# A change to a kernel

A Trainium2 kernel in raw Bass. Each change is traced through the code before it is run; then its result is given, and at the end why.

## The inputs

From the reference program:

~~~python
D_MODEL = 1024
BATCH = 1
SEQ = 512
DEPTH = 1
DEC_BATCH = 8
DEC_SEQ = 8
PAST_LEN = 4096
PAGE_SIZE = 128
POOL_WIDTH = D_MODEL // 2
POOL_WINDOWS = (2, 4, 8, 16)
N_POOL_GROUPS = len(POOL_WINDOWS)
POOL_GROUP = POOL_WIDTH // N_POOL_GROUPS
POOL_HIST = max(POOL_WINDOWS) - 1
N_HEADS = 8
HEAD_DIM = 64
ATTN_WIDTH = N_HEADS * HEAD_DIM
MOBA_BLOCK = 256
MOBA_TOPK = 3
Q_BLOCK = 128
ATTN_SCALE = HEAD_DIM ** -0.5
MIX_IN = POOL_WIDTH + 3 * ATTN_WIDTH
MIX_WIDTH = POOL_WIDTH + ATTN_WIDTH
N_GROUPS = 4
EXPERTS_PER_GROUP = 8
N_EXPERTS = N_GROUPS * EXPERTS_PER_GROUP
EXPERT_TOPK = 2
D_FF_EXPERT = D_MODEL // 2
ROW_BLOCK = 128
EPS = 1e-6
kernel_name = 'hymba_pool_moba_hmoe_step'
_drawn_inputs = setup_inputs
def setup_inputs(seed: int = 0) -> dict:
    key = jax.random.key(seed)
    ks = jax.random.split(key, 32)
    f32 = jnp.float32
    D = D_MODEL
    n_pages = PAST_LEN // PAGE_SIZE
    n_used = DEC_BATCH * n_pages
    n_phys = n_used + max(1, n_used // 4)
    def nrm(k, shape, scale):
        return jax.random.normal(k, shape, f32) * scale
    return {
        'x_prompt': nrm(ks[0], (BATCH, SEQ, D), 1.0),
        'x_sample': nrm(ks[1], (DEC_BATCH, DEC_SEQ, D), 1.0),
        'cache_k': nrm(ks[2], (DEPTH, n_phys, PAGE_SIZE, N_HEADS, HEAD_DIM), 1.0),
        'cache_v': nrm(ks[3], (DEPTH, n_phys, PAGE_SIZE, N_HEADS, HEAD_DIM), 1.0),
        'state_pool': nrm(ks[4], (DEPTH, DEC_BATCH, POOL_HIST, POOL_WIDTH), 1.0),
        'page_table': jax.random.permutation(ks[5], n_phys)[:n_used].reshape(DEC_BATCH, n_pages).astype(jnp.int32),
        'c_prompt': nrm(ks[6], (BATCH, D), 1.0),
        'c_sample': nrm(ks[7], (DEC_BATCH, D), 1.0),
        'w_ada': nrm(ks[8], (DEPTH, D, 6 * D), 0.5 * D ** -0.5),
        'b_ada': nrm(ks[9], (DEPTH, 6 * D), 0.01),
        'g_attn_norm': 1.0 + nrm(ks[10], (DEPTH, D), 0.02),
        'w_in': nrm(ks[11], (DEPTH, D, MIX_IN), D ** -0.5),
        'g_q': 1.0 + nrm(ks[12], (DEPTH, HEAD_DIM), 0.02),
        'g_k': 1.0 + nrm(ks[13], (DEPTH, HEAD_DIM), 0.02),
        'w_pool': nrm(ks[14], (DEPTH, N_POOL_GROUPS, POOL_GROUP, POOL_GROUP), POOL_GROUP ** -0.5),
        'pool_scale': 1.0 + nrm(ks[15], (DEPTH, POOL_WIDTH), 0.02),
        'w_out': nrm(ks[16], (DEPTH, MIX_WIDTH, D), MIX_WIDTH ** -0.5),
        'g_ffn_norm': 1.0 + nrm(ks[17], (DEPTH, D), 0.02),
        'w_group': nrm(ks[18], (DEPTH, D, N_GROUPS), D ** -0.5),
        'b_group': nrm(ks[19], (DEPTH, N_GROUPS), 0.01),
        'w_expert': nrm(ks[20], (DEPTH, D, N_EXPERTS), D ** -0.5),
        'b_expert': nrm(ks[21], (DEPTH, N_EXPERTS), 0.01),
        'w_gate': nrm(ks[22], (DEPTH, N_EXPERTS, D, D_FF_EXPERT), D ** -0.5),
        'w_up': nrm(ks[23], (DEPTH, N_EXPERTS, D, D_FF_EXPERT), D ** -0.5),
        'w_down': nrm(ks[24], (DEPTH, N_EXPERTS, D_FF_EXPERT, D), D_FF_EXPERT ** -0.5),
    }
def setup_inputs(seed=0):
    import zlib
    import numpy as np
    out = dict(_drawn_inputs(seed))
    spreads = {}
    factors = {'cache_v': 3.164,
     'b_ada': 3.716,
     'g_attn_norm': 2.992,
     'g_q': 8.0,
     'g_k': 2.809,
     'pool_scale': 8.0,
     'g_ffn_norm': 5.665,
     'b_group': 8.0,
     'b_expert': 31.433}
    for name, (base, spread) in spreads.items():
        noise = np.random.default_rng([zlib.crc32(name.encode()), seed]).standard_normal(out[name].shape)
        drawn = base * np.exp(spread * noise) if base else spread * noise
        out[name] = jnp.asarray(drawn.astype(out[name].dtype))
    for name, factor in factors.items():
        out[name] = (out[name] * factor).astype(out[name].dtype)
    return out
~~~

## The kernel

This version passes the check below. Parts that the changes do not touch are left out, as marked.

~~~python
import concourse.bass as bass
from concourse import mybir
from contextlib import ExitStack
import numpy as np
D = 1024
NP, NB, NQ = 512, 8, 8
NS = NB * NQ
NT = NP + NS
KT = D // 128
NSEQ = 1 + NB
PW, AW, HD, NH = 512, 512, 64, 8
HIST = 15
PAST, PAGE, BLK, TOPK = 4096, 128, 256, 3
NBLK = PAST // BLK
CH = 512
NCH = PAST // CH
PPC = CH // PAGE
NE, FF = 32, 512
RB = 64
MAXBLK = NE + 2 * NT // RB
NOV = MAXBLK - NE
TT = (NT + 127) // 128
# ... lines 23 to 25 left out
U = 4096
US = HIST + NQ
KVS = 6
UW = HIST + NP + NB * US
def const_layout():
    at, out = 0, {}
    for name, width in (("ident", 128), ("sel", NSEQ), ("heads", 128), ("before", 128), ("causal", NP),
                        ("jbias", BLK), ("blockoff", NBLK), ("newbias", NB // 2 * NS), ("iota", 64),
# ... lines 34 to 38 left out
def build_kernel(nc, d, o):
# ... lines 40 to 43 left out
    with ctx:
# ... lines 45 to 48 left out
        ring = sb("ring", [128, 6 * U])
        wbuf = sb("wbuf", [128, U])
        xP = wbuf[:, :].rearrange("p (k t) -> p k t", k=KT)
        uxr = sb("uxr", [128, 4 * UW])
        uX = uxr[:, :].rearrange("p (g t) -> p g t", g=4)
        rstd = uxr[:, 0:NT]
        xS = uxr[:, NT:NT + KT * NS].rearrange("p (k t) -> p k t", k=KT)
        hP, hS = sb("hP", [128, KT, NP]), sb("hS", [128, KT, NS])
# ... lines 57 to 59 left out
        qS, kS = sb("qS", [128, 4, NS]), sb("kS", [128, 4, NS])
        vS = sb("vS", [128, AW])
        modT = sb("modT", [128, 6 * KT, NSEQ])
        big = sb("big", [128, PAST + 128 + 33 * 64])
        L = big[:, 0:PAST + 128]
# ... lines 65 to 71 left out
        C = {n: cst[:, a:a + w] for n, (a, w) in CL.items()}
# ... lines 73 to 91 left out
        wrt = uxr[:, 1536:1536 + KT * 64].rearrange("p (k n) -> p k n", k=KT)
        brt = uxr[:, 2048:2084]
        zr, halves = uxr[:, 2176:2176 + NT], uxr[:, 2176 + NT:2212 + NT]
# ... lines 95 to 106 left out
        sumS, rS = kP[:, 1, 0:NS], kP[:, 1, NS:2 * NS]
        rms2 = sb("rms2", [128, 4])
        zst = [big[:, i * 512:(i + 1) * 512] for i in range(2)]
        B = [ctx.enter_context(nc.psum_tensor(f"bank{i}", [128, 512], f32)) for i in range(8)]
        h2d = nc.dram_tensor("h2d", (2 * NT, 512), f32, kind="Internal").ap()
        y2 = nc.dram_tensor("y2", (4 * NT, 512), f32, kind="Internal").ap()
        s = {n: sem(n) for n in (
            "small", "x_in", "filled", "wpool_in", "zeroed", "silu", "ada_part", "ada_copied", "ada_cols",
            "ada_done", "squared", "sums", "rooted", "h_scaled", "h_ready", "zP", "zS", "zS_copied", "zS_turned", "zP_out", "zS_out",
            "placed", "tails_staged", "hsq", "hsum", "hroot", "normed", "pooled", "ypool", "ypool_out",
            "q_staged", "new_scored", "new_out", "kv_used", "s_out", "g_summed", "exp_bias", "probs", "turned", "turned_out",
            "newT", "newT_out", "o_sum", "rinv_ready", "o_scaled", "oT", "oT_out", "x_back", "xP_back",
            "p_scores", "p_logits", "p_neg", "p_exp", "p_prob", "p_turned", "p_turned_out", "p_out", "p_valued", "p_stored",
            "wo_full0", "wo_full1", "mixP", "mixS", "mixS_copied", "mixS_turned", "res1", "res1S", "squared2",
# ... lines 121 to 127 stand in the diff
        kv_full = [sem(f"kv_full{i}") for i in range(KVS)]
        gathered = [sem(f"gathered{i}") for i in range(2)]
        y_back = [sem(f"y_back{i}") for i in range(TT)]
        y_scat = [sem(f"y_scattered{i}") for i in range(2)]
        e_full = [[sem(f"e_full{p}{i}") for i in range(3)] for p in range(2)]
        slot = [ring[:, i * U:(i + 1) * U].rearrange("p (k n) -> p k n", k=KT) for i in range(6)]
        win_slot = (4, 5, 2, 3)
        def kv_region(x):
            r_ = x % KVS
            if r_ < 4 or x >= 4 * NCH * 2:
                return ring[:, r_ * 2048:(r_ + 1) * 2048]
# ... lines 139 to 143 left out
        wo = [ring[:, i * U:(i + 1) * U].rearrange("p (k n) -> p k n", k=4) for i in (4, 3)]
        eslot = [[ring[:, i * U:(i + 1) * U] for i in three] for three in ((1, 2, 0), (5, 3, 4))]
        def chain(eng, sm, start=0):
            n = [0]
            def then(ins):
                n[0] += 1
                ins.then_inc(sm, 1)
                eng.wait_ge(sm, start + n[0])
            return then, n
        pPT = [[ring[:, 5 * U + 512 * (2 * i + h):5 * U + 512 * (2 * i + h + 1)].rearrange("p (t q) -> p t q", t=4)
                for h in range(2)] for i in range(2)]
        plog = [[ring[:, 5 * U + 2048 + 512 * (2 * i + h):5 * U + 2048 + 512 * (2 * i + h + 1)] for h in range(2)]
                for i in range(2)]
        pst = uxr[:, 2800:2812]
# ... lines 158 to 160 left out
        at = [0]
# ... lines 162 to 179 left out
        wts = sb("wts", [128, 2, TT])
# ... lines 181 to 208 left out
        gs = [mo(256) for _ in range(2)]
        aa = [mo(256) for _ in range(2)]
        aT = [mo(256) for _ in range(2)]
        Yo = [mo(512) for _ in range(2)]
        gix = [topi[:, i:i + 1] for i in range(2)]
# ... lines 214 to 226 stand in the diff
                skip_runtime_bounds_check_because="a page table names pages of the pool")[1]
        uxs = uX[:, :, HIST + NP:UW].rearrange("p g (b t) -> p g b t", b=NB)
        late_load = (10, 19, 24, 28, 37, 41)
        late_slot = (4, 4, 5, 4, 5, 4)
        late_nth = (2, 3, 2, 4, 3, 5)
# ... lines 232 to 236 left out
        def _(sp):
# ... lines 238 to 242 left out
            sp.dma_start(wbuf[:, :], d["xP"]).then_inc(s["x_in"], 16)
            sp.dma_start(uxr[:, NT:NT + KT * NS], d["xS"]).then_inc(s["x_in"], 16)
            w_ada, w_in = d["w_ada"], d["w_in"]
            for u in range(4):
                sp.dma_start(ring[:, u * U:(u + 1) * U], w_ada[u]).then_inc(slot_full[u], 16)
            for u in range(2):
                sp.dma_start(ring[:, (4 + u) * U:(5 + u) * U], w_in[u]).then_inc(slot_full[4 + u], 16)
            sp.dma_start(big[:, 5640:5640 + 4 * NB * HIST], d["hist"]).then_inc(s["filled"], 16)
            for u in (2, 3):
                sp.wait_ge(s["ada_part"], u + 1)
                sp.dma_start(ring[:, u * U:(u + 1) * U], w_in[u]).then_inc(slot_full[u], 16)
            sp.wait_ge(s["small"], 64)
            def late_ada(x):
# ... lines 256 to 263 left out
                sp.dma_start(ring[:, i * U:(i + 1) * U], w_ada[4 + j]).then_inc(slot_full[i], 16)
            def pair_loads(pr):
                for y in range(4 * NCH):
# ... lines 267 to 283 left out
                    if x == 21:
                        sp.wait_ge(s["tails_staged"], 5)
                        sp.dma_start(o["poolS"], tails).then_inc(s["stored"], 16)
                    if x == 66:
                        sp.wait_ge(s["normed"], 10)
                        sp.dma_start(ring[:, 4 * U:5 * U], d["w_out"][0]).then_inc(s["wo_full0"], 16)
                    if x == 68:
                        sp.dma_start(wbuf[:, :], d["xP"]).then_inc(s["xP_back"], 16)
                    if x == 74:
                        sp.wait_ge(s["ypool_out"], 4)
                        sp.dma_start(uxr[:, NT:NT + KT * NS], d["xS"]).then_inc(s["x_back"], 16)
                        sp.dma_start(uxr[:, 1536:1536 + KT * 64], d["w_route"]).then_inc(s["x_back"], 16)
                        sp.dma_start(brt, d["b_route"]).then_inc(s["x_back"], 16)
                    if x == 84:
                        sp.dma_start(o["kT"].rearrange("(j p) t -> p j t", p=128)[:, :, 0:NP], kP[:, :, :]).then_inc(s["stored"], 16)
                    if x == 88:
                        sp.wait_ge(s["zP_out"], 16)
                        sp.dma_start(o["v"][0:NP, :].rearrange("(r p) n -> p r n", p=128), vP[:, :, :]).then_inc(s["stored"], 16)
                    if x == 96:
                        sp.dma_start(ring[:, 3 * U:4 * U], d["w_out"][1]).then_inc(s["wo_full1"], 16)
# ... lines 304 to 306 left out
            def load_expert(e, p, blk=None):
                for i, w in enumerate((wg, wu, wd)):
                    if blk is not None:
                        sp.wait_ge(s[("gate_done", "gate_up", "down")[i]], blk + 1)
                    sp.dma_start(eslot[p][i], w[ds(e, 1), :, :].rearrange("a q n -> (a q) n")).then_inc(e_full[p][i], 16)
            sp.wait_ge(s["p_stored"], 16)
            sp.dma_start(ring[:, 5 * U:6 * U], w_ada[10]).then_inc(slot_full[5], 16)
# ... lines 314 to 318 left out
            sp.dma_start(ring[:, 3 * U:4 * U], w_ada[11]).then_inc(slot_full[3], 16)
# ... lines 320 to 330 left out
            sp.wait_ge(s["count_ready"], 1)
            n_pair = sp.value_load(nint[0:1, 0:1], min_val=NE // 2, max_val=MAXBLK // 2)
            with sp.Fori(0, n_pair - (NE // 2 - 1)) as i:
                for p in range(2):
                    e = sp.value_load(nint[0:1, ds(1 + 2 * i + p, 1)], min_val=0, max_val=NE - 1)
                    load_expert(e, p, 2 * i + (NE + p - 4))
# ... lines 337 to 354 stand in the diff
            sp.sem_inc(s["settle"], 1)
            sp.wait_ge(s["stored"], (5 + TT) * 16)
        @block.gpsimd
        def _(pool):
# ... lines 359 to 393 left out
            for k in range(KT):
                pool.wait_ge(s["h_scaled2"], k + 1)
                pool.tensor_scalar(hP[:, k, :], hP[:, k, :], modT[:, 3 * KT + k, 0:1], None, ALU.add).then_inc(s["h2_ready"], 1)
            pool.wait_ge(s["mixS"], 1)
            pool.tensor_scalar(spread_last[:, 0:64], C["iota"], 2.0, C["half"], ALU.mult, ALU.add).then_inc(s["placed"], 1)
            pool.wait_ge(s["placed"], 5)
            for j in range(NT // 64):
                pool.tensor_scalar(count2[:, 64 * j:64 * j + 64], spread_last[:, 0:64], 128.0 * j + 2, None, ALU.add)\
                    .then_inc(s["placed"], 1)
            pool.wait_ge(s["count_ready"], 1)
            n_last = pool.value_load(nint[0:1, 3 + NOV:4 + NOV], min_val=NE // 2 - 1, max_val=MAXBLK // 2 - 1)
# ... lines 405 to 408 left out
            def stage(dst, column, at):
                pool.sem_inc(s["settle"], 1)
                pool.tensor_copy(dst, column).then_inc(s["list_staged"], 1)
                pool.wait_ge(s["list_staged"], at)
            pool.memset(Xg[0], 0.0).then_inc(s["list_cleared"], 1)
            pool.memset(Xg[1], 0.0).then_inc(s["list_cleared"], 1)
            pool.wait_ge(s["listed_rows"], 1)
            pool.wait_ge(s["list_cleared"], 2)
            for n in range(3):
                if n == 2:
                    pool.wait_ge(s["x_turned"], 1)
# ... lines 420 to 423 left out
            def pool_expert(i, p, last):
# ... lines 425 to 427 left out
                pool.wait_ge(s["x_turned"], 2 * i + p + 2)
# ... lines 429 to 437 left out
                pool.indirect_dma_start(y2, bass.IndirectOffsetOnAxis(six[p][:, :], 0), Yo[p], None,
# ... lines 439 to 441 left out
            with pool.Fori(0, n_last) as i:
                for p in range(2):
                    pool_expert(i, p, False)
            pool.tensor_copy(last_two[:, 0:1], tblS[:, 0, ds(2 * n_last + 1, 1)]).then_inc(s["last_spread"], 1)
            pool.tensor_copy(last_two[:, 1:2], wtab[:, ds(2 * n_last + 1, 1)]).then_inc(s["last_spread"], 1)
            pool_expert(n_last, 0, False)
            pool_expert(n_last, 1, True)
        def norm_roots(act, sq_s, sum_s, root_s):
            for k in range(KT):
                act.activation(sq[:, k, 0:NP], xP[:, k, :], ACT.Square)
                act.activation(sq[:, k, NP:NT], xS[:, k, :], ACT.Square).then_inc(sq_s, 1)
            act.wait_ge(sum_s, 2)
            act.activation(rstd[:, 0:NP], B[4][:, :], ACT.Sqrt, scale=1.0 / D, bias=C["eps"])
            act.activation(rstd[:, NP:NT], B[5][:, 0:NS], ACT.Sqrt, scale=1.0 / D, bias=C["eps"]).then_inc(root_s, 1)
        def norm_shift(act, scaled_s, ready_s, shift):
            for k in range(KT):
                act.wait_ge(scaled_s, k + 2)
                act.activation(hP[:, k, :], hP[:, k, :], ACT.Identity, bias=modT[:, shift * KT + k, 0:1])\
                    .then_inc(ready_s, 1)
        def norm_pe(pe, sq_s, sum_s):
            for k in range(KT):
                pe.wait_ge(sq_s, k + 1)
                p_ = pe.matmul(B[4][:, :], ones[:, :], sq[:, k, 0:NP], start=k == 0, stop=k == KT - 1)
                s_ = pe.matmul(B[5][:, 0:NS], ones[:, :], sq[:, k, NP:NT], start=k == 0, stop=k == KT - 1)
# ... lines 466 to 511 left out
        def _(act):
# ... lines 513 to 517 left out
            for u in range(4):
                act.wait_ge(s["ada_part"], u + 1)
                act.activation((part[:, :], part2)[u % 2], B[u % 2][:, :], ACT.Copy).then_inc(s["ada_copied"], 1)
            norm_shift(act, s["h_scaled"], s["h_ready"], 0)
            act.wait_ge(s["zP"], 1)
            act.activation(uX[:, 0, HIST:HIST + NP], B[7][:, :], ACT.Copy).then_inc(s["zP_out"], 1)
# ... lines 524 to 538 left out
            act.activation(uX[:, 1, HIST:HIST + NP], B[4][:, :], ACT.Copy).then_inc(s["zP_out"], 1)
            def act_pair(pr, point):
                act.wait_ge(s["o_sum"], pr + 1)
                for c in range(NCH):
# ... lines 543 to 546 left out
                    for n in range(2):
                        ins = act.activation(unused[2 * (c % 4) + n], B[c % 2][:, BLK * n:BLK * (n + 1)], ACT.Copy,
                                             accum_out=gsum[:, 2 * c + n:2 * c + n + 1])
                    ins.then_inc(s["g_summed"], 1)
                    point(32 * pr + 2 * c + 1)
                act.wait_ge(s["exp_bias"], pr + 1)
                def turned_out(g):
# ... lines 554 to 556 left out
                    act.activation(PT[g % 3], B[g % 2][:, :], ACT.Copy).then_inc(s["turned_out"], 1)
# ... lines 558 to 571 left out
                act.activation(PTn, B[2][:, 128:256], ACT.Copy).then_inc(s["newT_out"], 1)
# ... lines 573 to 576 left out
                act.activation(On, B[4][:, 0:256], ACT.Copy, scale=rinv).then_inc(s["o_scaled"], 1)
# ... lines 578 to 580 left out
                for h in range(2):
                    act.activation(mS[64 * h:64 * h + 64, 4:8, 2 * NQ * pr:2 * NQ * (pr + 1)].rearrange("p j (s q) -> p j s q", s=2),
                                   oT[64 * h:64 * h + 64, :, :, NQ * h:NQ * h + NQ], ACT.Copy).then_inc(s["oT_out"], 1)
            def projected_out(x):
                if x == 0:
                    head_root(1)
                if x == 4:
                    act.wait_ge(s["normed"], 2)
                    act.dma_start(o["kT"].rearrange("(j p) t -> p j t", p=128)[:, :, NP:NT], kS[:, :, :]).then_inc(s["stored"], 16)
                    act.dma_start(o["v"][NP:NT, :], vS[0:NS, :]).then_inc(s["stored"], 16)
                if x in late_at:
                    j = late_at[x]
                    act.wait_ge(s["ada_part"], 5 + j)
                    for h in range(2):
                        act.activation(late_parts[h], B[7][:, 256 * h:256 * h + 256], ACT.Copy).then_inc(s["ada_copied"], 1)
                for i in root_at.get(x, ()):
                    head_root(i)
                if x in square_at:
                    if 2 in square_at[x]:
                        act.wait_ge(s["pooled"], 4)
                        act.wait_ge(s["stored"], 3 * 16)
# ... lines 602 to 607 left out
                if x - 1 in ypool_at:
                    g = ypool_at[x - 1]
                    act.wait_ge(s["ypool"], g + 1)
                    act.activation(mP[:, g, :], B[5 + g % 2][:, :], ACT.Copy, scale=pscale[:, g:g + 1])
                    act.activation(mS[:, g, :], B[7 - 4 * (g % 2)][:, 0:NS], ACT.Copy, scale=pscale[:, g:g + 1])\
                        .then_inc(s["ypool_out"], 1)
                if x - 1 in z_at:
# ... lines 615 to 619 left out
                    act.activation(dst, zbank[m][:, :], ACT.Copy).then_inc(s["zP_out"], 1)
                    if (i, m) == (3, 3):
                        act.dma_start(wpool, d["w_pool"].rearrange("g p n -> p g n")).then_inc(s["wpool_in"], 16)
            def turned_out_p(f):
                e, h = divmod(f, 2)
# ... lines 625 to 628 left out
                act.activation(pPT[e % 2][h][:, 0:i + 1, :], B[7][:, 0:128 * (i + 1)].rearrange("p (t q) -> p t q", q=128),
                               ACT.Copy).then_inc(s["p_turned_out"], 1)
            def prompt_out(g):
                if g in step_at:
# ... lines 633 to 637 left out
                    if x % 2 == 0 and 0 <= x // 2 - 2 < 16:
# ... lines 639 to 641 left out
                        act.activation(mP[:, 4 + j, 128 * i:128 * i + 128], B[3][:, 128:256], ACT.Copy).then_inc(s["p_stored"], 1)
# ... lines 643 to 650 left out
                if g in square2_at:
# ... lines 652 to 655 left out
                    act.activation(sqt[m % 2], xP[:, m, :], ACT.Square).then_inc(s["squared2"], 1)
                if g == 122:
                    act.wait_ge(s["sums2"], 1)
                    act.activation(rms2[:, :], B[2][:, 0:4], ACT.Sqrt, scale=1.0 / D, bias=C["eps"]).then_inc(s["rooted2"], 1)
# ... lines 660 to 666 left out
            act.activation(zoS, B[7][:, :], ACT.Copy).then_inc(s["mixS_copied"], 1)
            act.wait_ge(s["res1S"], 2)
            act.wait_ge(s["stored"], 5 * 16)
            act.activation(sqS, xS, ACT.Square).then_inc(s["sqS_done"], 1)
            act.wait_ge(s["route_parts"], 1)
            act.activation(zr[:, 0:NP], B[6][:, :], ACT.Copy).then_inc(s["route_copied"], 1)
            act.wait_ge(s["sumS_out"], 1)
            act.activation(rS, B[2][:, NS:2 * NS], ACT.Sqrt, scale=1.0 / D, bias=C["eps"]).then_inc(s["rootS"], 1)
            act.wait_ge(s["routeS"], 1)
            act.activation(zr[:, NP:NT], B[7][:, 0:NS], ACT.Copy).then_inc(s["routeS_copied"], 1)
            def tok_out(t):
                r = min(128, NT - 128 * (t // 2))
                act.wait_ge(s["h2_turn"], t + 1)
                act.activation(h2tok[0:r, t // 2, 512 * (t % 2):512 * (t % 2) + 512], B[t % 2][0:r, :], ACT.Copy)\
# ... lines 681 to 694 left out
            for j, halves_ in ((6, late_parts), (7, last_parts)):
                act.wait_ge(s["ada_part"], 5 + j)
                for h in range(2):
                    act.activation(halves_[h], (B[6], B[2])[j - 6][:, 256 * h:256 * h + 256], ACT.Copy).then_inc(s["ada_copied"], 1)
            act.wait_ge(s["count_ready"], 1)
            n_pair = act.value_load(nint[0:1, 0:1], min_val=NE // 2, max_val=MAXBLK // 2)
            act.wait_ge(s["x_turned"], 1)
            act.activation(XT[0], B[0][:, :], ACT.Copy).then_inc(s["xT_ready"], 1)
            with act.Fori(0, n_pair) as i:
                for p in range(2):
                    act.wait_ge(s["gate_up"], 2 * i + p + 1)
                    act.activation(gs[p], B[1][:, 0:256], ACT.Silu).then_inc(s["silu_ready"], 1)
                    act.wait_ge(s["a_turned"], 2 * i + p + 1)
# ... lines 708 to 720 stand in the diff
            dve.wait_ge(s["small"], 64)
            dve.wait_ge(s["rooted"], 1)
            then(dve.reciprocal(rstd, rstd))
            def ada_add(u, bank):
                dve.wait_ge(s["ada_cols"], u + 1)
                dve.tensor_tensor(modT[:, 4 * u:4 * u + 4, :], bank[:, 0:4 * NSEQ].rearrange("p (c s) -> p c s", s=NSEQ),
# ... lines 727 to 758 left out
            def dve_pair(pr, point):
# ... lines 760 to 762 left out
                for i in range(2):
                    for h in range(2):
                        ins = dve.tensor_scalar(qst[64 * h:64 * h + 64, i, :, 16 * i + NQ * h:16 * i + NQ * h + NQ],
                                                qS[64 * h:64 * h + 64, :, ds(NQ * (2 * pr + i), NQ)], 1.0, None, ALU.mult)
                ins.then_inc(s["q_staged"], 1)
                def new_keys():
                    dve.wait_ge(s["new_scored"], pr + 1)
                    dve.wait_ge(s["newT"], pr + 1)
                    dve.tensor_tensor_reduce(L[:, PAST:PAST + NS], B[3][:, 0:NS], nb[:, ds(pr, 1), :].rearrange("p a t -> p (a t)"),
# ... lines 772 to 774 left out
                else:
                    z_copied(1)
                    dve.tensor_copy(vS[0:NS, :], B[6][0:NS, :]).then_inc(s["zS_out"], 1)
                    dve.tensor_copy(kS[:, :, :], z_turned(1)[:, :, 1, :]).then_inc(s["zS_out"], 1)
                dve.wait_ge(s["turned"], 8 * pr + 1)
                for c in range(NCH):
# ... lines 781 to 787 left out
                    for n in range(2):
                        ins = dve.tensor_tensor_reduce(L[:, CH * c + BLK * n:CH * c + BLK * (n + 1)], B[c % 2][:, BLK * n:BLK * (n + 1)],
                                                       C["jbias"], 1.0, FLOOR, ALU.add, ALU.max, bmax[:, 2 * c + n:2 * c + n + 1])
                    ins.then_inc(s["s_out"], 1)
# ... lines 792 to 889 left out
                    dve.tensor_tensor(spread.rearrange("p (t n) -> p t n", t=4), C["ident"].unsqueeze(1).to_broadcast([128, 4, 128]),
                                      rms2[:, :].unsqueeze(2).to_broadcast([128, 4, 128]), ALU.mult).then_inc(s["rms_spread"], 1)
# ... lines 892 to 903 left out
            then(dve.tensor_tensor(halves, C["ident"][:, 0:36], C["ident"][:, 64:100], ALU.add))
# ... lines 905 to 920 left out
            then(dve.tensor_tensor(hS[:, :, :], hS[:, :, :], rS.unsqueeze(1).to_broadcast([128, KT, NS]), ALU.mult))
            dve.tensor_tensor(h4_, h4_, modT[:, 3 * KT:4 * KT, 1:NSEQ].unsqueeze(3)
                              .to_broadcast([128, KT, NB, NQ]), ALU.add).then_inc(s["h2S_ready"], 1)
            dve.wait_ge(s["stored"], 5 * 16)
# ... lines 925 to 932 left out
            then(dve.tensor_tensor(lg[0:NS, TT - 1, :], B[4][0:NS, (TT - 1) * 36:TT * 36], brt[0:NS, :], ALU.add))
            then(dve.tensor_copy(lg8[:, :, 0:4], lg[:, :, 0:4]))
            for t in range(TT):
                ins = dve.max(gtop[:, t, :], lg8[:, t, :])
            then(ins)
            for t in range(TT):
                ins = dve.max_index(gidx[:, t, :], gtop[:, t, :], lg8[:, t, :])
            then(ins)
# ... lines 941 to 949 left out
            for t in range(TT):
                ins = dve.max(etop[:, t, :], ein[:, t, :])
            then(ins)
            for t in range(TT):
                ins = dve.max_index(eidx[:, t, :], etop[:, t, :], ein[:, t, :])
            then(ins)
# ... lines 956 to 1007 left out
            then(dve.tensor_scalar(ovn[0:1, 0:NOV // 2], C["two"][0:1, 0:NOV // 2], incl[0:1, 31:32], None, ALU.is_lt))
# ... lines 1009 to 1013 left out
            dve.sem_inc(s["count_ready"], 1)
# ... lines 1015 to 1022 left out
            dve.sem_inc(s["listed_rows"], 1)
            dve.wait_ge(s["g_exp"], 1)
            then(dve.tensor_reduce(gw, gexp, AX.X, ALU.add))
            dve.wait_ge(s["g_exp"], 2)
            then(dve.scalar_tensor_tensor(eden, eex, 1.0, gw, ALU.add, ALU.mult))
            then(dve.reciprocal(wts[:, 0, :], eden))
            then(dve.tensor_tensor(wts[:, 1, :], wts[:, 0, :], eex, ALU.mult))
            dve.tensor_tensor(blks[:, :, 2, :].rearrange("p (t k) b -> p t k b", k=2),
# ... lines 1031 to 1036 stand in the diff
            then(dve.tensor_copy(wtab, B[3][:, 0:MAXBLK]))
            n_last = dve.value_load(nint[0:1, 3 + NOV:4 + NOV], min_val=NE // 2 - 1, max_val=MAXBLK // 2 - 1)
            def dve_expert(i, p):
                dve.wait_ge(s["silu_ready"], 2 * i + p + 1)
                dve.tensor_tensor(aa[p], gs[p], B[2][:, 0:256], ALU.mult).then_inc(s["act_ready"], 1)
                dve.wait_ge(s["down"], 2 * i + p + 1)
                dve.wait_ge(y_scat[p], 16 * i + 16)
                dve.tensor_copy(Yo[p], B[4 + p][:, :]).then_inc(s["y_out"], 1)
            with dve.Fori(0, n_last) as i:
                for p in range(2):
                    dve_expert(i, p)
            dve.wait_ge(s["last_spread"], 2)
            dve.wait_ge(s["placed"], 14)
            dve.tensor_scalar(spread_last, count2, last_two[:, 0:1], last_two[:, 1:2], ALU.is_equal, ALU.mult)\
                .then_inc(s["last_spread"], 1)
# ... lines 1052 to 1062 stand in the diff
                    dve.wait_ge(s["final"], need)
                then(dve.tensor_tensor(
                    add, bank.rearrange("p k (b q) -> p k b q", b=NB),
                    modT[:, 5 * KT + 4 * f:5 * KT + 4 * f + 4, 1:NSEQ].unsqueeze(3).to_broadcast([128, 4, NB, NQ]), ALU.mult))
# ... lines 1067 to 1097 stand in the diff
            pe.sem_inc(s["s_out"], 2)
            pe.sem_inc(s["g_summed"], 2)
            pe.sem_inc(s["turned"], 1)
            pe.sem_inc(s["turned_out"], 1)
            pe.sem_inc(s["newT"], 1)
# ... lines 1103 to 1109 left out
            def ada_part(bank, w):
                for k in range(KT):
                    j = k % 4
                    last = pe.matmul(bank[32 * j:32 * j + 32, :], scT[:, NSEQ * k:NSEQ * k + 32], w[:, k, :], start=k < 4, stop=k >= 4)
# ... lines 1114 to 1127 left out
            def pool_tile(m, bank, k):
                return pe.matmul(bank[:, :], slot[4][:, k, 128 * m:128 * m + 128], hP[:, k, :], start=k == 0, stop=k == KT - 1)
# ... lines 1130 to 1141 left out
            def turn_z(n):
                pe.wait_ge(s["zS_copied"], n + 1)
                for c in range(4):
                    last = pe.transpose(B[n][:, 128 * c:128 * c + 128], zst[n][:, 128 * c:128 * c + 128], C["ident"])
# ... lines 1146 to 1169 left out
            def pe_pair(pr, point):
# ... lines 1171 to 1175 left out
                def new_scores():
                    for j in range(4):
                        for i in range(2):
                            last = pe.matmul(B[3][32 * j:32 * j + 32, 0:NS], qst[:, i, j, :], kS[:, j, :], start=i == 0, stop=i == 1)
# ... lines 1180 to 1198 left out
                def values(p, i, rhs, first, final):
                    for j in range(4):
                        last = pe.matmul(B[4][32 * j:32 * j + 32, 128 * i:128 * i + 128], p[:, 32 * j:32 * j + 32],
                                         rhs[:, 128 * j:128 * j + 128], start=first, stop=final)
                    return last
                def chunk_values(g):
                    if g == 0:
                        pe.wait_ge(s["o_scaled"], pr + 1)
                        pe.matmul(B[4][:, 0:256], C["ident"], L[:, PAST + 64:PAST + 128].unsqueeze(1).to_broadcast([128, 4, 64]),
# ... lines 1208 to 1230 left out
                pe.transpose(B[2][:, 128:256], L[:, PAST:PAST + 128], C["ident"]).then_inc(s["newT"], 1)
# ... lines 1232 to 1238 left out
                pe.transpose(B[2][:, 368:496], On[:, 128:256], C["ident"]).then_inc(s["oT"], 1)
# ... lines 1240 to 1388 left out
            for c in range(4):
                last = pe.transpose(B[3][:, 128 * c:128 * c + 128], zoS[:, 128 * c:128 * c + 128], C["ident"])
# ... lines 1391 to 1395 left out
            pe.matmul(B[2][:, NS:2 * NS], ones[:, :], sumS, start=True, stop=True).then_inc(s["sumS_out"], 1)
# ... lines 1397 to 1401 left out
            for k in range(KT):
                h = k % 2
                last = pe.matmul(B[7][64 * h:64 * h + 64, 0:NS], wrt[:, k, :], hS[:, k, :], start=k < 2, stop=k >= KT - 2)
            last.then_inc(s["routeS"], 1)
            pe.wait_ge(s["routeS_copied"], 1)
            pe.matmul(B[4][0:NS, 144:180], zr[:, NP:NT], halves, start=True, stop=True).then_inc(s["route_scoresS"], 1)
            def tok(k, t):
                return hP[:, k, 128 * t:128 * t + 128] if t < 4 else hS[:, k, :]
            def turn_tok(t):
# ... lines 1411 to 1413 left out
                for k in range(4):
                    last = pe.transpose(B[t % 2][0:r, 128 * k:128 * k + 128], tok(4 * (t % 2) + k, t // 2), C["ident"])
# ... lines 1416 to 1422 left out
            def last_columns(j, bank, halves_):
                pe.wait_ge(s["ada_copied"], 4 + 2 * j + 2)
                for i in range(4):
                    last = pe.matmul(bank[:, NSEQ * i:NSEQ * (i + 1)], halves_[i // 2][:, 128 * (i % 2):128 * (i % 2) + 128],
# ... lines 1427 to 1433 left out
            def list_sum(bank, c):
                for x in range(2 * TT):
                    for h in range(2):
                        last = pe.matmul(bank[64 * h:64 * h + 64, 0:MAXBLK], rows[:, x, :], blks[:, x, c, :],
# ... lines 1438 to 1442 left out
            pe.wait_ge(s["count_ready"], 1)
            n_last = pe.value_load(nint[0:1, 3 + NOV:4 + NOV], min_val=NE // 2 - 1, max_val=MAXBLK // 2 - 1)
            pe.wait_ge(s["weights_listed"], 1)
            list_sum(B[3], 2).then_inc(s["weights_summed"], 1)
            def turn_rows(p):
                for c in range(4):
                    last = pe.transpose(B[0][:, 128 * c:128 * c + 128], Xg[p][:, 128 * c:128 * c + 128], C["ident"])
                last.then_inc(s["x_turned"], 1)
# ... lines 1451 to 1453 left out
            def pe_expert(i, p):
                xv = XT[p].rearrange("q (c h r) -> q c h r", c=4, h=2)
                pe.wait_ge(s["xT_ready"], 2 * i + p + 1)
                for w in range(2):
                    pe.wait_ge(e_full[p][w], 16 * i + 16)
                    wv = eslot[p][w].rearrange("q (k n) -> q k n", k=KT)
                    for k in range(KT):
                        h, c = divmod(k, 4)
# ... lines 1462 to 1464 left out
                    if w == 0:
                        last.then_inc(s["gate_done"], 1)
                last.then_inc(s["gate_up"], 1)
                pe.wait_ge(gathered[1 - p], 16 * i + 16 * (p + 1))
                turn_rows(1 - p)
                pe.wait_ge(s["act_ready"], 2 * i + p + 1)
                for c in range(2):
                    last = pe.transpose(B[3][:, 128 * c:128 * c + 128], aa[p][:, 128 * c:128 * c + 128], C["ident"])
                last.then_inc(s["a_turned"], 1)
# ... lines 1474 to 1478 left out
                for k in range(FF // 128):
                    f, c = divmod(k, 2)
# ... lines 1481 to 1483 left out
                last.then_inc(s["down"], 1)
            with pe.Fori(0, n_last) as i:
                for p in range(2):
                    pe_expert(i, p)
# ... lines 1488 to 1519 stand in the diff
    def put(name, a):
        at, w = lay[name]
        c[:a.shape[0], at:at + w] = a.reshape(a.shape[0], -1)
    p = np.arange(128)
    put("ident", np.eye(128))
# ... lines 1525 to 1534 left out
    sb_, si = np.arange(NS) // NQ, np.arange(NS) % NQ
    own = 2 * np.arange(NB // 2)[None] + (p % 32 // (2 * NQ))[:, None]
    ok = (sb_[None, None] == own[:, :, None]) & (si[None, None] <= q[:, :, None])
# ... lines 1538 to 1547 left out
    put("two", np.tile(2 * np.arange(NOV // 2), (128, 1)))
# ... lines 1549 to 1552 left out
def kernel(**inputs):
# ... lines 1554 to 1559 left out
    cols = lambda v: v.reshape(-1, 128).T
    x = _np.concatenate([a["x_prompt"].reshape(NP, D), a["x_sample"].reshape(NS, D)])
# ... lines 1562 to 1569 left out
    arr = {
        "xP": cc(x[:NP].reshape(NP, KT, 128).transpose(2, 1, 0)).reshape(128, -1),
        "xS": cc(x[NP:].reshape(NS, KT, 128).transpose(2, 1, 0)).reshape(128, -1), "cT": cc(c9.T), "consts": constants(), "pages": a["page_table"].reshape(1, -1),
        "gcols": cc(_np.concatenate([cols(a["g_attn_norm"][0]), cols(a["g_ffn_norm"][0]), gq, gk, cols(a["pool_scale"][0]), cols(a["b_ada"][0])], 1)),
# ... lines 1574 to 1581 left out
    outs = {"yT": (D, NT), "kT": (AW, NT), "v": (NT, AW), "poolS": (128, 4 * NSEQ * HIST)}
# ... lines 1583 to 1587 left out
    y, k, v, pl = (_np.asarray(r[f"out_{n}"]) for n in ("yT", "kT", "v", "poolS"))
# ... lines 1589 to 1593 left out
~~~

## The check

Each version is built for the chip and then run in the instruction-level simulator with its race detector on. The run must end, and the outputs must be finite and agree with the reference within bounds. A version can fail by a data race, a semaphore race, a deadlock, NaN or inf, wrong values, a read of memory that it has not written, or a refusal by the build. The simulator fills memory that was never written with NaN and refuses most reads of bytes that still belong to an earlier tile.

## Change 1, to the kernel above

~~~diff
--- before.py
+++ after.py
@@ -121,7 +121,7 @@
             "sq_summed", "sums2", "rooted2", "rms_spread", "rms_out", "sqS_done", "sumS_ready", "sumS_out", "rootS", "h2S_ready",
             "routeS", "routeS_copied", "route_scoresS", "h_scaled2", "h2_ready", "h2_turn",
             "h2_out", "h2_stored", "route_parts", "route_copied", "route_scores", "g_exp_in", "g_exp", "hot", "ranked", "listed", "lists_summed",
-            "listed_rows", "weights_listed", "weights_summed", "last_spread", "list_staged", "list_cleared", "x_turned", "xT_ready", "gate_done", "gate_up", "count_ready", "silu_ready", "act_ready", "a_turned",
+            "listed_rows", "weights_listed", "weights_spread", "weights_summed", "last_spread", "list_staged", "list_cleared", "x_turned", "xT_ready", "gate_done", "gate_up", "count_ready", "silu_ready", "act_ready", "a_turned",
             "aT_ready", "down", "y_out", "weighted", "combined", "c_turned", "final", "stored",
             "dve", "choice", "sum_ready", "pool", "settle")}
         slot_full = [sem(f"slot_full{i}") for i in range(6)]
@@ -214,13 +214,12 @@
         six = [topi[:, 2 + i:3 + i] for i in range(2)]
         spread_last = big[:, 5120:5120 + NT]
         count2 = big[:, 5120 + NT:5120 + 2 * NT]
-        join_bank = [[B[6], B[7]], [B[4], B[5]], [B[2], B[3]], [B[6], B[7]], [B[4], B[5]]]
-        NJ = 10
+        wdiag = uxr[:, 1536:2048].rearrange("p (t k n) -> p t k n", t=2, k=2)
         wtab = big[:, 5120 + 2 * NT:5120 + 2 * NT + MAXBLK]
         last_two = topf[:, 0:2]
         zeros = uxr[:, 0:512]
         yb = [[ring[:, (2 * i + j) * 1024:(2 * i + j + 1) * 1024] for j in range(2)] for i in range(TT)]
-        yc = [ring[:, (2 * TT + i) * 1024:(2 * TT + 1 + i) * 1024] for i in range(2)]
+        yc = [ring[:, (2 * TT + i) * 1024:(2 * TT + 1 + i) * 1024] for i in range(TT - 2)]
         def sp_pages(ap):
             return nc.values_load_multi_w_load_instructions(
                 ap, engines=(mybir.EngineType.SP,), min_val=0, max_val=d["v"].shape[0] - 1,
@@ -337,18 +336,18 @@
             sp.wait_ge(y_scat[0], 16 * n_pair + 16)
             sp.wait_ge(y_scat[1], 16 * n_pair)
             sp.sem_inc(s["settle"], 1)
-            for t in range(TT):
+            for t in (TT - 1, *range(TT - 1)):
                 r = min(128, NT - 128 * t)
                 for k in range(2):
                     a = 2 * (k * NT + 128 * t)
                     sp.dma_start(yb[t][k][0:r, :], y2[a:a + 2 * r, :].rearrange("(p h) n -> p (h n)", h=2))\
                         .then_inc(y_back[t], 16)
             yT = o["yT"].rearrange("(k p) t -> p k t", p=128)
-            for t in range(TT - 1):
-                sp.wait_ge(s["final"], NJ + KT * (t + 1))
-                sp.dma_start(yT[:, :, 128 * t:128 * t + 128], xP[:, :, 128 * t:128 * t + 128]).then_inc(s["stored"], 16)
-            sp.wait_ge(s["final"], NJ + KT * (TT - 1) + 2)
+            sp.wait_ge(s["final"], 2)
             sp.dma_start(yT[:, :, NP:NT], xS[:, :, :]).then_inc(s["stored"], 16)
+            for c in range(4):
+                sp.wait_ge(s["final"], 2 + 2 * (c + 1))
+                sp.dma_start(yT[:, 2 * c:2 * c + 2, 0:NP], xP[:, 2 * c:2 * c + 2, :]).then_inc(s["stored"], 16)
             for p in range(2):
                 sp.sem_inc(s["settle"], 1)
                 sp.wait_ge(gathered[p], 16 * n_pair + 16 * (2 - p))
@@ -708,13 +707,9 @@
                     act.activation(aT[p], B[3][:, 0:256], ACT.Copy).then_inc(s["aT_ready"], 1)
                     act.wait_ge(s["x_turned"], 2 * i + p + 2)
                     act.activation(XT[1 - p], B[0][:, :], ACT.Copy).then_inc(s["xT_ready"], 1)
-            for t in range(TT):
-                r = min(128, NT - 128 * t)
+            for t in range(TT - 2):
                 act.wait_ge(y_back[t], 32)
-                if t >= 2:
-                    act.wait_ge(s["c_turned"], NJ + 2 * t - 2)
-                act.activation(yc[t % 2][0:r, :], yb[t][0][0:r, :], ACT.Copy, scale=wts[0:r, 0, t:t + 1])\
-                    .then_inc(s["weighted"], 1)
+                act.activation(yc[t], yb[t][0], ACT.Copy, scale=wts[:, 0, t:t + 1]).then_inc(s["weighted"], 1)
         @block.vector
         def _(dve):
             then, n = chain(dve, s["dve"])
@@ -1031,6 +1026,10 @@
                               blks[:, :, 0, :].rearrange("p (t k) b -> p t k b", k=2),
                               wts[:, :, :].rearrange("p k t -> p t k").unsqueeze(3).to_broadcast([128, TT, 2, MAXBLK]),
                               ALU.mult).then_inc(s["weights_listed"], 1)
+            for t in range(2):
+                for k in range(2):
+                    ins = dve.tensor_scalar(wdiag[:, t, k, :], C["ident"], wts[:, k, TT - 2 + t:TT - 1 + t], None, ALU.mult)
+            ins.then_inc(s["weights_spread"], 1)
             ada_add(4 + 6, B[6])
             ada_add(4 + 7, B[2])
             dve.wait_ge(s["weights_summed"], 1)
@@ -1052,11 +1051,9 @@
             for p in range(2):
                 dve_expert(n_last, p)
             def combine(t):
-                r = min(128, NT - 128 * t)
                 dve.wait_ge(y_back[t], 32)
                 dve.wait_ge(s["weighted"], t + 1)
-                dve.scalar_tensor_tensor(yc[t % 2][0:r, :], yb[t][1][0:r, :], wts[0:r, 1, t:t + 1], yc[t % 2][0:r, :],
-                                         ALU.mult, ALU.add).then_inc(s["combined"], 1)
+                dve.scalar_tensor_tensor(yc[t], yb[t][1], wts[:, 1, t:t + 1], yc[t], ALU.mult, ALU.add).then_inc(s["combined"], 1)
             def join_sample(f, bank, need):
                 add = part[:, 0:4 * NS].rearrange("p (k b q) -> p k b q", k=4, b=NB)
                 if need is not None:
@@ -1067,31 +1064,16 @@
                 dve.tensor_tensor(xS[:, 4 * f:4 * f + 4, :], xS[:, 4 * f:4 * f + 4, :],
                                   part[:, 0:4 * NS].rearrange("p (k t) -> p k t", k=4), ALU.add).then_inc(s["final"], 1)
             dve.wait_ge(s["ada_done"], 14)
-            for c in range(4):
-                for h in range(2):
-                    k = 4 * h + c
-                    dve.wait_ge(s["c_turned"], 2 * c + h + 1)
-                    dve.scalar_tensor_tensor(xP[:, k, :], join_bank[c][h][:, :], modT[:, 5 * KT + k, 0:1], xP[:, k, :],
-                                             ALU.mult, ALU.add).then_inc(s["final"], 1)
+            combine(0)
+            dve.wait_ge(s["c_turned"], 1)
             for f in range(2):
-                dve.wait_ge(s["c_turned"], NJ - 1 + f)
-                join_sample(f, join_bank[4][f][:, 0:4 * NS].rearrange("p (k t) -> p k t", k=4), NJ - 1 if f else None)
-            dve.wait_ge(s["final"], NJ)
-            combine(0)
-            for t in range(TT):
-                if t < TT - 1:
-                    combine(t + 1)
-                for f in range(2):
-                    dve.wait_ge(s["c_turned"], NJ + 2 * t + f + 1)
-                    bank = B[2 * (t % 2) + f]
-                    if t < TT - 1:
-                        for k in range(4 * f, 4 * f + 4):
-                            x = xP[:, k, 128 * t:128 * t + 128]
-                            dve.scalar_tensor_tensor(x, bank[:, (k % 4) * 128:(k % 4) * 128 + 128], modT[:, 5 * KT + k, 0:1], x,
-                                                     ALU.mult, ALU.add).then_inc(s["final"], 1)
-                    else:
-                        join_sample(f, bank[:, :].rearrange("p (k t) -> p k t", k=4)[:, :, 0:NS],
-                                    NJ + KT * t + f if f else None)
+                join_sample(f, B[6 + f][:, 0:256].rearrange("p (k t) -> p k t", k=4), f or None)
+            for t in range(1, TT - 2):
+                combine(t)
+            for k in range(KT):
+                dve.wait_ge(s["c_turned"], 2 + k)
+                dve.scalar_tensor_tensor(xP[:, k, :], B[k][:, :], modT[:, 5 * KT + k, 0:1], xP[:, k, :],
+                                         ALU.mult, ALU.add).then_inc(s["final"], 1)
         @block.tensor
         def _(pe):
             pe.sem_inc(s["ada_done"], 2)
@@ -1488,32 +1470,41 @@
             for p in range(2):
                 pe_expert(n_last, p)
             pe.wait_ge(s["last_spread"], 3)
+            pe.wait_ge(s["weights_spread"], 1)
+            pe.wait_ge(s["xT_ready"], 2 * n_last + 3)
             pe.wait_ge(s["y_out"], 2 * n_last + 4)
-            for c in range(4):
-                if c == 3:
+            def own(k, cols, a, n):
+                h, c = divmod(k, 4)
+                pe.matmul(B[6 + h if n == NS else k][:, cols:cols + n], Yo[1][64 * h:64 * h + 64, 128 * c:128 * c + 128],
+                          spread_last[64 * h:64 * h + 64, a:a + n], start=True, stop=False)
+            def turn(t, k):
+                pe.matmul(B[k][:, 128 * t:128 * t + 128], yc[t][:, 128 * k:128 * k + 128], C["ident"], start=False, stop=False)
+            def turn_weighted(t, k, bank):
+                r = min(128, NT - 128 * t)
+                for i in range(2):
+                    last = pe.matmul(bank[:, 0:r], yb[t][i][:, 128 * k:128 * k + 128], wdiag[:, t - (TT - 2), i, 0:r],
+                                     start=False, stop=i == 1)
+                return last
+            pe.wait_ge(y_back[TT - 1], 32)
+            for k in range(KT):
+                own(k, NS * (k % 4), NP, NS)
+                last = turn_weighted(TT - 1, k, B[6 + k // 4][:, NS * (k % 4):NS * (k % 4) + NS])
+            last.then_inc(s["c_turned"], 1)
+            for k in range(KT - 2):
+                own(k, 0, 0, NP)
+            for t in range(TT - 2):
+                pe.wait_ge(s["combined"], t + 1)
+                if t == TT - 3:
                     pe.wait_ge(s["final"], 2)
-                for h in range(2):
-                    pe.matmul(join_bank[c][h][:, :], Yo[1][64 * h:64 * h + 64, 128 * c:128 * c + 128],
-                              spread_last[64 * h:64 * h + 64, 0:NP], start=True, stop=True).then_inc(s["c_turned"], 1)
-            pe.wait_ge(s["final"], 4)
-            for c in range(4):
-                for h in range(2):
-                    last = pe.matmul(join_bank[4][h][:, NS * c:NS * c + NS], Yo[1][64 * h:64 * h + 64, 128 * c:128 * c + 128],
-                                     spread_last[64 * h:64 * h + 64, NP:NT], start=True, stop=True)
-                    if c == 3:
-                        last.then_inc(s["c_turned"], 1)
-            for t in range(TT):
-                r = min(128, NT - 128 * t)
-                pe.wait_ge(s["combined"], t + 1)
-                if t == 1:
-                    pe.wait_ge(s["final"], 6)
-                if t >= 2:
-                    pe.wait_ge(s["final"], NJ + KT * (t - 1))
-                for k in range(KT):
-                    last = pe.transpose(B[2 * (t % 2) + k // 4][:, 128 * (k % 4):128 * (k % 4) + r],
-                                        yc[t % 2][0:r, 128 * k:128 * k + 128], C["ident"][0:r, 0:r])
-                    if k % 4 == 3:
-                        last.then_inc(s["c_turned"], 1)
+                    for k in range(KT - 2, KT):
+                        own(k, 0, 0, NP)
+                        for i in range(t):
+                            turn(i, k)
+                for k in range(KT if t == TT - 3 else KT - 2):
+                    turn(t, k)
+            pe.wait_ge(y_back[TT - 2], 32)
+            for k in range(KT):
+                turn_weighted(TT - 2, k, B[k][:, 384:512]).then_inc(s["c_turned"], 1)
 def constants():
     lay, width = const_layout()
     c = np.zeros((128, width), np.float32)
~~~

### Trace

1. The diff, hunk by hunk.
- Names: adds the semaphore `weights_spread`.
- Buffers: drops `join_bank` and `NJ`, adds `wdiag = uxr[:, 1536:2048]`, and grows `yc` from 2 to TT-2 = 3 tiles of ring.
- SP: loads `yb[TT-1]` first; stores xS at `final` 2, then xP in four pairs of k.
- ACT: weights only t = 0, 1, 2, with no reuse wait.
- DVE: writes four `wdiag` blocks; `combine` uses full rows; the joins are reordered and xP is added once per k from B[k].
- PE: `own`, `turn` and `turn_weighted` accumulate into banks 0-7; waits on `weights_spread` and `xT_ready` are added.

2. Sizes. NT = 576, TT = 5. `yb` takes ring columns 0..10239; `yc[0..2]` take 10240..13311 of 24576. `wdiag` is 2*2*128 = 512 columns, which is exactly 1536:2048. The printed semaphore names plus the arrays come to 150, below the 256 on the core, of which some are reserved.

3. Does `yc[2]`, at 12288..13311, hit a live weight? That is ring slot 3, which is `eslot[1][1]`, the up weights of p = 1. SP's wait on `y_scat[0]` says nothing about the last p = 1 block. The writer is ACT, though, and its loop ended with `act.wait_ge(s["gate_up"], 2 * i + p + 1)` at i = n_pair-1, p = 1. `gate_up` sits on the last w = 1 matmul, and the Trainium skill's TensorE page states that matmuls complete in program order. The reads of slot 3 are therefore over, and PE had itself waited for `e_full[1][1]`. `yc[0]` and `yc[1]` lie in slot 2, `eslot[0][1]`, covered by the same wait. No later load follows, because n_pair pairs are all consumed.

4. Is `wdiag` over live bytes? The last printed user of 1536:2048 before it is `wrt`, read last by the `routeS` matmuls. PE then issues the `route_scoresS` product into B[4] columns 144:180, which DVE reads as `B[4][0:NS, (TT - 1) * 36:TT * 36]` before the top-k. The DVE wait itself is in left-out lines, but the data passes that way. `wdiag` comes much later on DVE. `brt` starts at 2048, xS ends at 1088, zr starts at 2176. The home of the `mo` buffers is left out, so an overlap there is neither shown nor excluded.

5. Are the operands of `wdiag` ready? `wts[:, 0, :]` and `wts[:, 1, :]` are both written through `then`, which waits. The slice `wts[:, k, TT - 2 + t:TT - 1 + t]` is column 3 for t = 0 and 4 for t = 1, a [128,1] fp32 pointer scalar. The increment rides on the fourth DVE write, and PE waits `weights_spread` 1 before using any.

6. Sample tile, t = 4, r = 64: does the K = 128 product read bad rows? DMA fills only `yb[4][k][0:64]`, while `turn_weighted` reads `yb[t][i][:, ...]`, all 128 rows. Rows 64..127 at columns 8192..10239 hold old expert weights of slot 2, written and finite, loaded under `e_full[0][1]`, which PE awaited. The moving operand `wdiag[:, 1, i, 0:64]` is ident times a weight, so rows 64..127 are zero there provided the weights in those rows are finite. They are: the existing `blks` product over all 128 rows feeds `list_sum`, where a NaN would already spoil all of `yT`. The contribution is zero.

7. Are the banks free before `own`? B[0] is read last by ACT for XT. ACT makes 1 + 2*n_pair = 2*n_last+3 increments of `xT_ready`, exactly the new wait. B[1] is closed by silu_ready, then act_ready; B[2] by act_ready. B[3] is read into aT by ACT before the XT copy, so the same wait covers it. B[4] and B[5] are covered by `y_out` 2*n_last+4. B[6] and B[7] were the first banks written here before too; the last printed reader of B[6] is `ada_add(4 + 6, B[6])`, ahead of the expert loop on DVE's in-order queue, whose `y_out` PE awaits. B[7]'s last printed reader is ACT's zr copy, and PE waits `routeS_copied` for it.

8. Accumulation, sample banks. k = 0: own writes B[6] 0:64 with start, and two products add with start=False. k = 1: start clears the bits of the whole bank, but columns 0:64 are finished, and data is not cleared. k = 7 is B[7] 192:256. No group is open while another starts, so the has_written rule in the Trainium skill's PSUM page does no damage. DVE's view of 0:256 as k=4, t=64 matches `NS * (k % 4)`.

9. Accumulation, prompt banks. own(k,0,0,512) with start sets all 512 columns of B[k], for k = 0..5. t = 0 and 1 add columns 0:128 and 128:256. At t = 2, after `final` 2, own(6), own(7) and their turns for i = 0, 1 follow; then turn(2,k) for k = 0..7. Last come columns 384:512 from tile 3. Nothing restarts a bank. Could the missing stop on columns 0:384 matter? The same PSUM page says last_mm has no observable effect on hardware.

10. Row tiles: own uses K = 64, and later products K = 128 in the same bank. The 128-row product occupies every row group, including own's, so it is not a disjoint row tile running beside it; each bank sees only one half h.

11. Values. Yo half h, column block c is feature 128*(4h+c), and `divmod(k, 4)` gives that. yc.T times ident puts features on partitions and tokens on columns; wdiag weights both top-2 rows. Every token tile gets both experts once.

12. Counts. c_turned: 1, then 2..9; DVE waits 1, then 2 + k up to 9. final: 2 from the joins, then 8; SP waits 2, 4, 6, 8, 10. `f or None` gives None, then 1, protecting `part`. weighted and combined reach 3; PE waits at most 3. stored: 1 + 4 = 5 DMAs, which matches `(5 + TT) * 16` as before.

13. Could a cycle form? DVE does combine(0), then waits c_turned 1, which needs only `y_back[4]` and earlier events. The joins give final 2, then combine(1) and combine(2). PE waits combined 1, 2, 3, then final 2. The SP loads wait on none of this. The order closes.

14. Conflicts at the tail: DVE reads B[k] after c_turned 2+k while PE writes B[k+1], a different bank. PE touches 6 and 7 only after `final` 2. xP pairs are stored only after their increments.

15. Weighing: no fault stands. The riskiest new access is `yc[2]` in slot 3, closed by ACT's last `gate_up` wait; the remaining doubt is `wdiag` against unseen `mo` placements. The forecast is that the version passes.

Verdict before the run: it passes the check (chance of passing: 85 in 100).

### Result

The version passed the check. It also gave the right result on a Trainium2 chip.

## Why change 1 passed

A near version failed with a data race:

~~~text
PsumBankConflict: PSUM bank conflict (core 0): PE WRITE(bank7) and the earlier PE WRITE(bank7) both use PSUM bank 7, partitions 0-31, and nothing orders them: the earlier instruction is PE instruction #3708 and engine PE is only synchronized with PE instructions through #3696. PSUM collision: two Tensor Engine matmuls from different row tiles (stationary operands at SBUF partitions 0 and 64, tiling mode 64x128) write the same PSUM bank quadrant (partitions 0-127 and 0-127) without ordering. The PE array runs different row tiles of one tiling mode concurrently; on trn2 this is NRT error 1004 (PSUM_COLLISION) at 4 or more fp32 columns per matmul and silently wrong sums at 1-2 columns.
[cut]
~~~

From that version to this one:

~~~diff
--- before.py
+++ after.py
@@ -1068,5 +1068,5 @@
             dve.wait_ge(s["c_turned"], 1)
             for f in range(2):
-                join_sample(f, B[7][:, 256 * f:256 * f + 256].rearrange("p (k t) -> p k t", k=4), f or None)
+                join_sample(f, B[6 + f][:, 0:256].rearrange("p (k t) -> p k t", k=4), f or None)
             for t in range(1, TT - 2):
                 combine(t)
@@ -1476,5 +1476,5 @@
             def own(k, cols, a, n):
                 h, c = divmod(k, 4)
-                pe.matmul(B[7 if n == NS else k][:, cols:cols + n], Yo[1][64 * h:64 * h + 64, 128 * c:128 * c + 128],
+                pe.matmul(B[6 + h if n == NS else k][:, cols:cols + n], Yo[1][64 * h:64 * h + 64, 128 * c:128 * c + 128],
                           spread_last[64 * h:64 * h + 64, a:a + n], start=True, stop=False)
             def turn(t, k):
@@ -1483,13 +1483,13 @@
                 r = min(128, NT - 128 * t)
                 for i in range(2):
-                    last = pe.matmul(bank[:, 0:r], yb[t][i][0:r, 128 * k:128 * k + 128], wdiag[0:r, t - (TT - 2), i, 0:r],
+                    last = pe.matmul(bank[:, 0:r], yb[t][i][:, 128 * k:128 * k + 128], wdiag[:, t - (TT - 2), i, 0:r],
                                      start=False, stop=i == 1)
                 return last
             pe.wait_ge(y_back[TT - 1], 32)
             for k in range(KT):
-                own(k, NS * k, NP, NS)
-                last = turn_weighted(TT - 1, k, B[7][:, NS * k:NS * k + NS])
+                own(k, NS * (k % 4), NP, NS)
+                last = turn_weighted(TT - 1, k, B[6 + k // 4][:, NS * (k % 4):NS * (k % 4) + NS])
             last.then_inc(s["c_turned"], 1)
-            for k in range(KT - 1):
+            for k in range(KT - 2):
                 own(k, 0, 0, NP)
             for t in range(TT - 2):
@@ -1497,8 +1497,9 @@
                 if t == TT - 3:
                     pe.wait_ge(s["final"], 2)
-                    own(KT - 1, 0, 0, NP)
-                    for i in range(t):
-                        turn(i, KT - 1)
-                for k in range(KT if t == TT - 3 else KT - 1):
+                    for k in range(KT - 2, KT):
+                        own(k, 0, 0, NP)
+                        for i in range(t):
+                            turn(i, k)
+                for k in range(KT if t == TT - 3 else KT - 2):
                     turn(t, k)
             pe.wait_ge(y_back[TT - 2], 32)
~~~

The easiest place to break was the sample tile. `own` takes its stationary rows from `Yo[1][64 * h:64 * h + 64, ...]`, so h = 0 and h = 1 are different row tiles.

The near version put all eight k into `B[7 if n == NS else k]` and gave `turn_weighted` only rows `0:r`, with r = 64. Its message names bank 7 and stationary partitions 0 and 64 in mode 64x128. The pair is likely the last `turn_weighted` of k = 3 (partition 0) and `own(4)` (partition 64): k = 0..3 issue 12 matmuls, and 3696 to 3708 is 12 instructions.

The deciding rule is in the message, and the PSUM page agrees: different row tiles of one tiling mode may not write one bank quadrant unordered.

Two edits remove this. `B[6 + h if n == NS else k]` gives each half its own bank. Taking `yb[t][i][:, ...]` over all 128 rows stops `turn_weighted` from being a partition-0 row tile beside `own` at 64 for k = 4..7. Either edit alone was not run.

Bank 6 still receives both halves: sample h = 0, later prompt `own(6)` with h = 1. `pe.wait_ge(s["final"], 2)` stands between them, after DVE has waited `c_turned` 1. `range(KT - 2)` keeps k = 6 and 7 behind that wait.

The trace in hindsight. Steps 9 and 10 decided it, though the final step ranked `yc[2]` as riskiest rather than the row tiles.

Step 10 is false in "each bank sees only one half h": bank 6 gets h = 0 from sample k = 0..3 and h = 1 from prompt `own(6)`. The `final` 2 wait, noted in step 9, orders them. Its point about 128-row products is what removes the near version's second exposure.

Step 14 is false in "PE touches 6 and 7 only after `final` 2": the sample products write both banks before it, as step 8 says.

Steps 4 and 7 rested partly on left-out lines. The simulator pass settles the `wdiag` overlap doubt and the finite rows of step 6 for this run; the chip gave the right result separately.

To carry over. When matmuls whose stationary operands start at different partitions are packed into one PSUM bank quadrant, list the row tile of every write to that bank quadrant, partial-row products included, and find the wait or explicit drain between any two of one tiling mode that differ.
